# A change to a kernel

A Trainium2 kernel in raw Bass. Each change is traced through the code before it is run; then its result is given, and at the end why.

## The inputs

From the reference program:

~~~python
D_MODEL = 1024
BATCH = 1
SEQ = 512
DEPTH = 1
HEAD_DIM = 64
MIX_WIDTH = D_MODEL
N_GROUPS = 4
GROUP_WIDTH = MIX_WIDTH // N_GROUPS
HEADS_PER_GROUP = GROUP_WIDTH // HEAD_DIM
FOX_HEADS = HEADS_PER_GROUP
MOBA_HEADS = HEADS_PER_GROUP
SB_HEADS = HEADS_PER_GROUP
SWA_HEADS = HEADS_PER_GROUP
SWA_KV_HEADS = SWA_HEADS // 2
SWA_KV_WIDTH = SWA_KV_HEADS * HEAD_DIM
QUERY_BLOCK = 128
MOBA_BLOCK = 256
MOBA_TOPK = 3
MOBA_QUERY_CHUNK = 32
SWA_WINDOW = 128
NUM_BUCKETS = 32
REL_MAX_DISTANCE = 1024
RMS_EPS = 1e-6
FORGET_BIAS_INIT = 2.0
NEG_INF = -1e30
ATTN_SCALE = HEAD_DIM ** -0.5
SPLIT_SIZES = (
    GROUP_WIDTH, GROUP_WIDTH, GROUP_WIDTH, FOX_HEADS, GROUP_WIDTH,
    GROUP_WIDTH, GROUP_WIDTH, GROUP_WIDTH, GROUP_WIDTH,
    GROUP_WIDTH, GROUP_WIDTH, GROUP_WIDTH, GROUP_WIDTH,
    GROUP_WIDTH, SWA_KV_WIDTH, SWA_KV_WIDTH, GROUP_WIDTH,
)
IN_WIDTH = sum(SPLIT_SIZES)
N_NSA_HEADS = 8
N_KV_HEADS = 2
GQA_GROUP = N_NSA_HEADS // N_KV_HEADS
N_BRANCHES = 3
def setup_inputs(seed=0):
    out = dict(first_inputs(seed))
    for name, value in second_inputs(seed + 1).items():
        if name != "x":
            out[name + "_2"] = value
    return out
def setup_inputs(seed=0):
    import zlib
    import numpy as np
    out = dict(_drawn_inputs(seed))
    spreads = {}
    factors = {'norm_gain': 5.256,
     'b_forget': 5.201,
     'fox_qk_gain': 8.0,
     'moba_qk_gain': 8.0,
     'swa_qk_gain': 8.0,
     'sinks': 64.0,
     'rel_bias': 6.99,
     'cmp_pos_k_2': 64.0,
     'gmlp_ln_b_2': 200.0,
     'rel_bias_2': 39.853,
     'norm_mix_pre_2': 8.0,
     'norm_mix_post_2': 21.85,
     'norm_ffn_pre_2': 8.0,
     'norm_ffn_post_2': 25.487,
     'cmp_w1_k_2': 8.0,
     'cmp_w2_k_2': 8.0,
     'cmp_pos_v_2': 8.0,
     'cmp_w1_v_2': 7.229,
     'cmp_w2_v_2': 4.146,
     'gmlp_ln_g_2': 64.0,
     'gmlp_b_s_2': 53.232}
    for name, (base, spread) in spreads.items():
        noise = np.random.default_rng([zlib.crc32(name.encode()), seed]).standard_normal(out[name].shape)
        drawn = base * np.exp(spread * noise) if base else spread * noise
        out[name] = jnp.asarray(drawn.astype(out[name].dtype))
    for name, factor in factors.items():
        out[name] = (out[name] * factor).astype(out[name].dtype)
    return out
~~~

## The kernel

This version passes the check below. Parts that the changes do not touch are left out, as marked.

~~~python
from contextlib import ExitStack
import numpy as np
import concourse.bass as bass
from concourse import mybir
F32 = mybir.dt.float32
F32R = mybir.dt.float32r
BF16 = mybir.dt.bfloat16
ALU = mybir.AluOpType
ACT = mybir.ActivationFunctionType
AX = mybir.AxisListType
P = 128
SEQ = 512
D = 1024
NT = SEQ // P
KD = D // P
HD = 64
EPS = 1e-6
LN_EPS = 1e-5
MASK = -1e30
FLOOR = -1e29
QSCALE = HD ** -0.5
FF = 2816
NCMP = 31
RING = 6
FQ, FV, FG = 0, 512, 772
MQ, MV, MG = 1028, 1540, 1796
SQ_, SV, SG_ = 2052, 2564, 2820
WQ, WG = 3076, 3588
# ... lines 29 to 39 left out
W_OUT = [[(0, 512)], [(512, 512)]]
GU_CHUNKS = FF // 256
DOWN_TILES = FF // P
HALVES = {"out2": (1, 0)}
BY_ROWS = {("out2", 1): 3, ("down", DOWN_TILES - 1): 2}
FULL = [[(3, 0, 4)], [(2, 0, 3), (0, 0, 1)], [(1, 0, 2)]]
BAND = [[(1, 0, 2), (2, 1, 2)], [(3, 2, 2), (0, 0, 1)]]
KEYS = [[0], [1, 3], [2]]
KEY_COLS = {0: 0, 1: 512, 3: 896, 2: 1024}
POS = {3: 0, 2: 1, 0: 2, 1: 3}
def rel_bucket_of(dist, max_distance):
    half = 16
    d = np.maximum(dist, 0)
    ratio = np.log(np.maximum(d, half).astype(np.float32) / np.float32(half)).astype(np.float32)
    large = half + (ratio / np.float32(np.log(max_distance / half)) * np.float32(half)).astype(np.int32)
    return np.where(d < half, d, np.minimum(large, 31))
def one_hot(dist, valid, max_distance):
    out = np.zeros((33, len(dist)), np.float32)
    b = rel_bucket_of(dist, max_distance)
    out[b[valid], np.nonzero(valid)[0]] = 1.0
    out[32, ~valid] = MASK
    return out
def constants():
# ... lines 63 to 67 left out
    return {
        "ident": np.eye(P, dtype=np.float32),
        "tri_ones": np.concatenate([tri, np.ones((P, 384), np.float32)], 1),
        "suffix": np.ascontiguousarray(tri.T),
        "causal": np.where(i[None, :] > i[:, None], np.float32(MASK), np.float32(0)),
        "strict": np.where(i[:, None] >= i[None, :], np.float32(MASK), np.float32(0)),
        "hot_full": one_hot(d_full, d_full >= 0, 1024),
        "hot_band": one_hot(d_band, (d_band >= 0) & (d_band < 128), 1024),
# ... lines 76 to 98 left out
def halves(phase):
    return HALVES.get(phase, (0, 1))
def k_tile(phase, n):
    return 4 * halves(phase)[n // 4] + n % 4
def make_timeline(first, n_slots):
    tl = []
    def hi_lo(s):
        if s + 4 < n_slots:
            tl.append(("split", s + 4))
    def mm(phase, c, n, per=1):
        for j in range(per):
            hi_lo(first[phase, c] + n * per + j)
        tl.append(("mm", phase, c, n))
# ... lines 112 to 118 left out
    def at(tick, *steps):
        queue[tick] += list(steps)
    def softmax_head(tick, name, h, plan, lag_t=2, lag_o=4):
        for g in range(len(plan)):
            at(tick + g, ("S", name, h, g))
            at(tick + g + lag_t, ("T", name, h, g))
            at(tick + g + lag_o, ("O", name, h, g))
    for name, tick in (("fox", 8), ("moba", 24), ("swa", 48)):
        step = 2 if name == "fox" else 1
# ... lines 128 to 149 left out
    def flush(tick, *product):
        def order(step):
            return 0.5 if step[:2] == ("qt", "cmp") else rank[step[0]]
        steps = sorted(queue[tick], key=order)
        tl.extend(x for x in steps if order(x) <= 1)
        if product:
            mm(*product)
            if product[2] == KD - 1:
                tl.append(("ev", *product[:2]))
        tl.extend(x for x in steps if order(x) > 1)
        queue[tick] = []
# ... lines 161 to 304 left out
def hybrid_two_block_kernel(nc, a, c, out):
    groups, first, n_slots = slots_and_groups()
    timeline = make_timeline(first, n_slots)
    nth, seen = {}, {}
    def kind(step):
        k = step[0]
        return {"S": "sc", "Z": "sc", "C": "sc", "CS": "sc", "hidden": "sc", "gm": "sc", "cmpkv": "sc",
                "T": "tr", "F": "tr", "CT": "tr", "qt": "tr", "gm_w": "tr",
                "OS": "o", "O": "o", "CO": "o", "qa": "ms", "gm_a": "ms"}.get(k, k)
    def by_pool(step):
        return step[1] == "in1" and step[3] == 1
    for step in timeline:
        k_ = "gx_pool" if step[0] == "gx" and by_pool(step) else kind(step)
        nth[step] = seen.get(k_, 0)
        seen[k_] = nth[step] + 1
    with ExitStack() as ctx:
        def sem(name):
            return ctx.enter_context(nc.semaphore(name))
        BASE = 16512
        def at(name, kb, shape, dtype=F32):
            return nc.alloc_sbuf_tensor_at(name, [P] + shape, dtype, offset=BASE + int(kb * 1024))
        XT = at("XT", 0, [KD, 2, SEQ], F32R)
        WR = at("WR", 32, [RING, 2, 512], F32R)
        RAW = at("RAW", 56, [2, 4, 512])
        R1 = at("R1", 72, [NT, D])
        R2 = at("R2", 88, [NT, D])
        ident = at("ident_sb", 104, [P])
        identb = at("identb", 104.5, [P], BF16)
        causal = at("causal_sb", 104.75, [P], BF16)
        strict = at("strict_sb", 105, [P], BF16)
        tri = at("tri_sb", 105.25, [512], F32R)
        suffix = at("suffix_sb", 107.25, [P], F32R)
        gain = [at("gain0", 107.75, [D]), at("gain1", 111.75, [D])]
        sq = at("sq", 115.75, [512])
        st = at("st", 117.75, [520])
        lf_parts = at("lf_parts", 117.75 + 520 / 256, [2, 16], F32R)
        cmp_bias = at("cmp_bias", 120, [NT, 8, 32])
        prob = at("prob", 124, [2, 1280])
        squares = at("squares", 124, [NT, 640])[:, :, 0:512]
        squares_gu = at("squares_gu", 134, [2, 1280])
        probT = at("probT", 134, [1280])
        V1 = at("V1", 139, [NT, 896])
        qk_nat = at("qk_nat", 153, [NT, 512])
        qkT1 = at("qkT1", 161, [2, 4, SEQ])
        bias_moba = at("bias_moba", 177, [4, 512])
        bias_swa = at("bias_swa", 185, [4, 256])
        fox_c = at("fox_c", 189, [4, 512])
# ... lines 352 to 356 left out
        hot_cmp = at("hot_cmp", 179, [1024])
        rows = at("rows", 199, [1664])
        stage = at("stage", 197.5, [384])
        V2 = at("V2", 139, [NT, 2, P])
        hot_parts = at("hot_parts", 183, [1024], F32R)
        tab_parts = at("tab_parts", 117.75 + 560 / 256, [16], F32R)
        nat2 = at("nat2", 143, [NT, 512])
# ... lines 364 to 385 left out
        qk_gain = st[:, 4:10]
        pos = st[:, 10:42]
        gmlp_b = st[:, 42:50]
        b_forget = st[:, 50:54]
        sinks = st[:, 54:58]
        ss = st[:, 58:62]
        rr = st[:, 62:66]
        ms8 = st[:, 66:74]
        rr8 = st[:, 74:82]
        lf = st[:, 82:98]
        lf_a = st[:, 98:114]
        lf_u = st[:, 114:130]
        mx = st[:, 130:146]
        nm = st[:, 146:162]
        sm = st[:, 162:178]
        es = st[:, 178:194]
        ri = st[:, 194:210]
        gates = st[:, 210:306]
        g_tmp = st[:, 306:402]
        cm8 = st[:, 402:410]
        cs8 = st[:, 410:418]
        cf8 = st[:, 418:450]
        tab1 = st[:, 450:458]
        tab2 = st[:, 458:466]
        negmu = st[:, 466:470]
        ss_g = st[:, 474:478]
        rr_g = st[:, 478:482]
        ss_a = st[:, 470:474]
        psum = ctx.enter_context(nc.psum_tensor("psum", [P, 8, 512], F32))
        MM = [psum[:, i, :] for i in range(4)]
        SC = [psum[:, 4, :], psum[:, 5, :]]
        TR = psum[:, 6, :]
        OB = psum[:, 7, :]
        XB = [psum[:, 4 + i, :] for i in range(4)]
        WINDOWS = psum[:, 6:8, :].rearrange("p b n -> p (b n)")
        SET = [[psum[:, i, :] for i in range(4)], [psum[:, 4 + i, :] for i in range(4)]]
        rows_d = nc.dram_tensor("rows_scratch", [20, 640], F32, kind="Internal").ap()
        rep_d = nc.dram_tensor("rep_scratch", [20, P, 640], F32, kind="Internal").ap()
        repb_d = nc.dram_tensor("repb_scratch", [4, P, 384], F32, kind="Internal").ap()
        s_x = [sem(f"x_landed{t}") for t in range(NT)]
        s_gain = sem("gain_landed")
        s_const = sem("consts_landed")
# ... lines 428 to 469 left out
        sc_out = sem("scores_out_of_psum")
# ... lines 471 to 483 left out
        tab_out = sem("tables_out")
# ... lines 485 to 496 left out
        def group_cols(phase, chunk):
            return {"in1": CHUNKS1, "out1": W_OUT, "in2": CHUNKS2, "out2": W_OUT}[phase][chunk]
        weights = {"in1": a["w_in"], "out1": a["w_out"], "in2": a["w_in_2"], "out2": a["w_out_2"],
                   "gu": a["w_gate_up_2"], "down": a["w_down_2"]}
        def evac_engine(phase, chunk, t):
            if phase == "out1":
                return "dve"
            return "act" if t % 2 == 0 else "dve"
        ev_count = {}
        n_act = n_dve = 0
        for step in timeline:
# ... lines 508 to 517 left out
        def wait_evacuated(eng, step):
            eng.wait_ge(ev_act, ev_count[step][0])
            eng.wait_ge(ev_dve, ev_count[step][1])
        HEADS = {"fox": (FULL, 4), "moba": (FULL, 4), "swa": (BAND, 4), "slc": (FULL, 8), "win": (FULL, 8)}
        def prev_head(name, h):
            if h:
                return (name, h - 1)
            return {"fox": None, "moba": ("fox", 3), "swa": ("sb", 3), "slc": ("cmp", 3), "win": ("slc", 7)}[name]
        def last_o(head):
            name, h = head
            if name == "sb":
                return ("OS", h)
            if name == "cmp":
                return ("CO", h)
            return ("O", name, h, len(HEADS[name][0]) - 1)
        def head_index(name, h):
            return {"fox": 0, "moba": 4, "swa": 12, "slc": 0, "win": 8}[name] + h
        def segments(plan, g):
            col = 0
            n = sum(len(x) for x in plan[:g])
            for i, j, m in plan[g]:
                yield i, j, m, col, n
                col += m * P
                n += 1
        def width(plan, g):
            return P * sum(m for _, _, m in plan[g])
        GROUP_AT = [0, 512, 1024]
        KINDS1 = {"fox": 0, "moba": 1, "sb": 2, "swa": 3}
        def q_of(name, h):
            e = 64 * (h % 2)
            if name in KINDS1:
                return qkT1[e:e + 64, KINDS1[name] % 2, h // 2, :]
            return qS[:, h, :]
        def k_of(name, h, x=0):
            e = 64 * (h % 2)
            if name in KINDS1:
                return qkT1[e:e + 64, KINDS1[name] % 2, 2 + h // 2, :]
            return kS[0 if name == "slc" else 1][:, x, h // 4, :]
        def v_of(name, h, j):
            if name in ("slc", "win"):
                return V2[:, j, 0 if name == "slc" else 1, :], h // 4
            if name == "swa":
                return V1[:, j, 768:896], h // 2
            lo = 256 * KINDS1[name] + P * (h // 2)
            return V1[:, j, lo:lo + P], h % 2
        def bias_of(name, h, i, m):
            if name == "fox":
                return fox_c[:, h, 0:m * P]
            if name == "moba":
                return bias_moba[:, h, 384 - P * i:512]
            if name == "swa":
                return bias_swa[:, h, 256 - m * P:256]
            return bias_t5[:, h, 384 - P * i:512]
        def q_ready(name):
            return {"slc": ("qt", "q", 3), "win": ("qt", "win", 3)}.get(name, ("qt", name, 3))
        high_index = {}
        for step in timeline:
# ... lines 575 to 577 left out
        for step in timeline:
            if step[0] == "S":
                e_index[step[1:]] = len(e_index) + 1
        def evacuate(eng, phase, ch, t):
            act_ = eng is nc.scalar
            def copy(o, i):
                if phase == "out2":
                    return eng.activation(o, i, ACT.Copy) if act_ else eng.tensor_copy(o, i)
                r = rr[:, t:t + 1]
                return eng.activation(o, i, ACT.Copy, scale=r) if act_ else eng.tensor_scalar(o, i, r, None, ALU.mult)
# ... lines 588 to 604 left out
            elif phase == "in2":
# ... lines 606 to 613 left out
                elif ch == 2:
                    for e in range(2):
                        yield copy(nat2[:, t, 0:256].rearrange("p (g e d) -> p g e d", g=2, e=2)[:, :, e, :],
                                   m[:, 0:128].rearrange("p (g d) -> p g d", g=2))
                    yield copy(V2[:, t, 1, :], m[:, 128:256])
                    yield copy(g_tmp.rearrange("p (c q) -> p c q", q=4)[:, :, POS[t]], m[:, 256:280])
                elif ch == 3:
                    yield copy(zv[:, t, :], m)
                elif ch == 4:
# ... lines 623 to 626 left out
        def wait_bank(eng, phase, ch, t):
            if t < NT - 1:
                eng.wait_ge(bank_full, (NT - 1) * chunk_ends.index(("mm", phase, ch, KD - 1)) + t + 1)
            else:
                eng.wait_ge(w_used, first[phase, ch] + KD)
        def by_dve(step):
            return step[3] == 0
        def take_transposed(eng, step):
            _, name, h, g = step
            w = width(HEADS[name][0], g)
            eng.wait_ge(tr_in, nth[step] + 1)
            prev = prev_head(name, h)
            if prev is not None:
                same = prev[0] in HEADS and HEADS[prev[0]][0] is HEADS[name][0]
                eng.wait_ge(o_in, nth[("O", *prev, g) if same else last_o(prev)] + 1)
            dst, src = probT[:, GROUP_AT[g]:GROUP_AT[g] + w], TR[:, 0:w]
            (eng.activation(dst, src, ACT.Copy) if eng is nc.scalar else eng.tensor_copy(dst, src)).then_inc(tr_out, 1)
        def xt_bank(step):
            _, phase, t, hf = step
            if (phase, hf) in (("in1", 0), ("in1", 1), ("out1", 0), ("out2", 1)):
                return ("mm", (2 * t + hf) % 4 if phase == "in1" else t)
            return ("xb", t % 2 if phase == "in2" else t)
        xt_before, by_bank = {}, {}
        for step in timeline:
# ... lines 651 to 653 left out
        def wait_rows(eng, phase, hf, count):
            eng.wait_ge(count, nth["xt", phase, 3, hf] + 1)
        o_heads = {}
        n_heads = 0
        for step in timeline:
# ... lines 659 to 664 left out
        def _(sp):
            def bcast(dst, src, n):
                return sp.dma_start(dst, src.rearrange("o n -> o n").broadcast_to([P, n]))
            x_v = a["x"].rearrange("o (t p) d -> p (o t) d", p=P)
            raw_count = [0, 0]
            def load_group(g):
# ... lines 671 to 674 left out
                W = weights[phase]
# ... lines 676 to 688 left out
            def load_tables():
                sp.dma_start(tab1[0:32, :], a["rel_bias"]).then_inc(s_tab, 16)
                sp.dma_start(tab2[0:32, :], a["rel_bias_2"]).then_inc(s_tab, 16)
                for name, lo, n in (("hot_full", 0, 640), ("hot_band", 640, 384), ("hot_t5", 1024, 640)):
                    sp.dma_start(hots[0:33, lo:lo + n], c[name]).then_inc(s_tab, 16)
            def small_loads():
                sp.dma_start(tri_raw[:, 0:512], c["tri_ones"]).then_inc(s_const, 16)
                sp.dma_start(tri_raw[:, 512:640], c["suffix"]).then_inc(s_const, 16)
                sp.dma_start(stage[:, 0:128], c["causal"]).then_inc(s_const, 16)
                sp.dma_start(stage[:, 128:256], c["strict"]).then_inc(s_const, 16)
                with nc.allow_non_contiguous_dma(reason="gains as columns: a few hundred words, once"):
                    for n, name in enumerate(("fox_qk_gain", "moba_qk_gain", "swa_qk_gain")):
                        for e in range(2):
                            sp.dma_start(qk_gain[64 * e:64 * e + 64, 2 * n:2 * n + 2],
                                         a[name].rearrange("o j d -> d (o j)")).then_inc(s_const, 16)
                bcast(b_forget, a["b_forget"], 4).then_inc(s_const, 16)
                bcast(sinks, a["sinks"], 4).then_inc(s_const, 16)
            def store_rows():
                sp.wait_ge(tab_out, 4)
                sp.dma_start(rows_d[0:4, 0:640], rows[0:4, 0:640]).then_inc(s_rows, 16)
                sp.dma_start(rows_d[4:8, 0:384], rows[4:8, 640:1024]).then_inc(s_rows, 16)
                sp.dma_start(rows_d[8:16, 0:640], rows[0:8, 1024:1664]).then_inc(s_rows, 16)
            def replicate_rows():
                sp.wait_ge(s_rows, 48)
                for lo, n in ((0, 4), (8, 8)):
                    for h in range(lo, lo + n):
                        sp.dma_start(rep_d[h], rows_d[h:h + 1, :].broadcast_to([P, 640])).then_inc(s_rep, 16)
                for h in range(4):
                    sp.dma_start(repb_d[h], rows_d[4 + h:5 + h, 0:384].broadcast_to([P, 384])).then_inc(s_rep, 16)
            def skewed(dst, rep, h, n, pitch):
                return sp.dma_start(dst, bass.AP(rep.tensor, h * P * pitch + P - 1, [[pitch - 1, P], [1, n]]))
            def load_bias1():
                sp.wait_ge(s_rep, 16 * 16)
                for h in range(4):
                    skewed(bias_moba[:, h, :], rep_d, h, 512, 640).then_inc(s_bias1, 16)
                for h in range(4):
                    skewed(bias_swa[:, h, :], repb_d, h, 256, 384).then_inc(s_bias1, 16)
            def load_bias2():
                sp.wait_ge(tr_in, nth["F", 3, 2] + 1)
                sp.wait_ge(sp_done, 4)
                for h in range(8):
                    skewed(bias_t5[:, h, :], rep_d, 8 + h, 512, 640).then_inc(s_bias2, 16)
            def load_hot_cmp():
                sp.wait_ge(sc_out, nth["S", "moba", 3, 2] + 1)
                sp.dma_start(hot_cmp[0:33, :], c["hot_cmp"]).then_inc(s_cmp, 16)
            def load_x_again():
                sp.wait_ge(sc_in, nth["S", "swa", 3, 1] + 1)
                sp.dma_start(x_again[:, :, :], x_v).then_inc(s_xa, 16)
            def load_w1(which):
                if which == "k":
                    wait_evacuated(sp, ("ev", "out1", 1))
                else:
                    sp.wait_ge(sc_in, nth["hidden", 0] + 1)
                src = a[f"cmp_w1_{which}_2"]
                sp.dma_start(w1[:, :, :], src.rearrange("o (m p) f -> p (o m) f", p=P)).then_inc(s_w1, 16)
            def load_small2():
                for e in range(2):
                    sp.dma_start(w2k[:, :, 64 * e:64 * e + 64],
                                 a["cmp_w2_k_2"].rearrange("o (f p) d -> p (o f) d", p=P)).then_inc(s_small2, 16)
                sp.dma_start(w2v[:, :, :], a["cmp_w2_v_2"].rearrange("o (f p) d -> p (o f) d", p=P)).then_inc(s_small2, 16)
                with nc.allow_non_contiguous_dma(reason="position rows as columns, once"):
                    for n, name in enumerate(("cmp_pos_k_2", "cmp_pos_v_2")):
                        v = a[name].rearrange("o (m e) d -> e d (o m)", e=2)
                        for e in range(2):
                            sp.dma_start(pos[64 * e:64 * e + 64, 16 * n:16 * n + 16], v[e]).then_inc(s_small2, 16)
                    sp.dma_start(gmlp_b, a["gmlp_b_s_2"].rearrange("o g t -> t (o g)")).then_inc(s_small2, 16)
            def load_gmlp():
                sp.wait_ge(w_used, first["in2", 4] + KD)
                sp.dma_start(ws_nat[:, :, :], a["gmlp_w_s_2"].rearrange("o g t s -> t (o g) s")).then_inc(s_gm_in, 16)
                bcast(ln_g[:, :], a["gmlp_ln_g_2"], 512).then_inc(s_gm_in, 16)
                bcast(ln_b[:, :], a["gmlp_ln_b_2"], 512).then_inc(s_gm_in, 16)
            def load_gain(n, name, pre):
                if pre is not None:
                    sp.wait_ge(pre[0], pre[1])
                bcast(gain[n][:, :], a[name], D).then_inc(s_gain, 16)
# ... lines 764 to 798 left out
        def _(pe):
            def product(outp, stationary, moving, start, stop):
                for n, (x, y) in enumerate(((0, 0), (0, 1), (1, 0))):
                    last = pe.matmul(outp, stationary(x), moving(y), start=start and n == 0, stop=stop and n == 2)
                return last
            def distance_rows():
                pe.wait_ge(s_tab, 80)
                pe.wait_ge(setup_dve, 1)
                for n, (bank, table) in enumerate(((SC[0], tab1), (SC[1], tab1), (TR, tab2), (OB, tab2))):
                    lo, hi = (0, 512, 1024, 1536, 1664)[n:n + 2]
                    pe.matmul(bank[0:8, 0:hi - lo], table[0:33, :], hots[0:33, lo:hi], start=True, stop=True).then_inc(tab_done, 1)
            def wait_tr(step):
                if nth[step]:
                    pe.wait_ge(tr_out, nth[step])
                else:
                    pe.wait_ge(tab_out, 3)
            def wait_sc(step):
                if nth[step] >= 2:
                    pe.wait_ge(sc_out, nth[step] - 1)
            for step in timeline:
# ... lines 819 to 994 left out
                elif what == "O":
# ... lines 996 to 1012 left out
                    for i, j, m, col, n in segments(plan, g):
                        for b in range(m):
                            at_ = GROUP_AT[g] + col + b * P
                            last = pe.matmul(OB[:, P * n:P * n + P], probT[:, at_:at_ + P], v_of(name, h, j + b)[0],
                                             start=b == 0, stop=b == m - 1)
                    last.then_inc(o_in, 1)
                elif what == "Z":
                    _, h, g = step
# ... lines 1021 to 1122 left out
        def _(act):
            link_n = [0]
            def link(ins):
                link_n[0] += 1
                ins.then_inc(a_chain, 1)
                act.wait_ge(a_chain, link_n[0])
# ... lines 1129 to 1135 left out
            for step in timeline:
# ... lines 1137 to 1156 left out
                elif what == "qt" and step[1] in ("q", "slc", "win"):
# ... lines 1158 to 1165 left out
                    else:
                        if name == "slc" and t == 0:
                            act.wait_ge(sc_in, nth["hidden", 1] + 1)
                        last = act.activation(kS[0 if name == "slc" else 1][:, 0, :, tok],
                                              TR[:, 0:256].rearrange("p (g n) -> p g n", g=2), ACT.Copy)
                    last.then_inc(high_done, 1)
                elif what == "sqa":
                    t = step[1]
                    if t == 0:
                        wait_evacuated(act, ("ev", "out2", 0))
                        act.wait_ge(tr_in, seen["tr"])
                    act.activation(squares[:, t, :], R1[:, t, 0:512], ACT.Square, accum_out=ss_a[:, t:t + 1]).then_inc(sqa_done, 1)
                elif what == "sq":
                    _, name, t = step
# ... lines 1180 to 1243 left out
                elif what == "logf":
                    act.wait_ge(lf_pre, 1)
                    link(act.activation(lf_a, lf_a, ACT.Exp))
                    act.activation(lf_a, lf_a, ACT.Ln, bias=1.0).then_inc(lf_act, 1)
                elif what == "S":
                    _, name, h, g = step
                    plan = HEADS[name][0]
                    act.wait_ge(sc_out, nth[step] + 1)
                    hi = head_index(name, h)
                    buf = prob[:, hi % 2, GROUP_AT[g]:GROUP_AT[g] + width(plan, g)]
                    sl = 4 * (hi % 4)
                    for i, j, m, col, n in segments(plan, g):
                        last = act.activation(buf[:, col:col + m * P], buf[:, col:col + m * P], ACT.Exp,
                                              bias=nm[:, sl + n:sl + n + 1], accum_out=sm[:, sl + n:sl + n + 1])
                        if name == "swa":
                            last = act.activation(es[:, sl + n:sl + n + 1], nm[:, sl + n:sl + n + 1], ACT.Exp, bias=sinks[:, h:h + 1])
                    last.then_inc(e_done, 1)
                elif what == "sp":
                    h = step[1]
                    act.wait_ge(sp_abs, h + 1)
                    link(act.activation(soft[:, :], soft[:, :], ACT.Exp))
                    act.activation(soft[:, :], soft[:, :], ACT.Ln, bias=1.0).then_inc(sp_ln, 1)
                elif what == "F":
                    _, h, g = step
# ... lines 1268 to 1300 left out
                elif what == "act":
# ... lines 1302 to 1305 left out
                    if kt >= 8:
                        act.wait_ge(w_used, first["down", kt - 8] + 2)
                    act.activation(XT[:, kt % 8, 0, :], actT[:, kt, :], ACT.Copy).then_inc(act_hi, 1)
        @block.vector
        def _(dve):
            link_n = [0]
            def link(ins):
                link_n[0] += 1
                ins.then_inc(v_chain, 1)
                dve.wait_ge(v_chain, link_n[0])
            dve.memset(half, -0.5)
            dve.memset(tab1[32:33, :], 1.0)
            dve.memset(tab2[32:33, :], 1.0).then_inc(setup_dve, 1)
            dve.sem_inc(setup_dve, 1)
            def setup():
                dve.wait_ge(s_const, 16 * 12)
                dve.wait_ge(s_ident, 16)
                dve.tensor_copy(identb[:, :], ident[:, :])
                dve.tensor_copy(causal[:, :], stage[:, 0:128])
                dve.tensor_copy(tri[:, :], tri_raw[:, 0:512])
                dve.tensor_copy(suffix[:, :], tri_raw[:, 512:640])
                dve.tensor_copy(strict[:, :], stage[:, 128:256])
                for n in range(3):
                    last = dve.tensor_scalar(qk_gain[:, 2 * n:2 * n + 1], qk_gain[:, 2 * n:2 * n + 1], QSCALE, None, ALU.mult)
                last.then_inc(setup_dve, 1)
                dve.wait_ge(setup_dve, 3)
            for step in timeline:
                what = step[0]
                if what == "rows_out":
                    for n, bank in enumerate((SC[0], SC[1], TR, OB)):
                        lo, hi = (0, 512, 1024, 1536, 1664)[n:n + 2]
                        dve.wait_ge(tab_done, n + 1)
                        dve.tensor_copy(rows[0:8, lo:hi], bank[0:8, 0:hi - lo]).then_inc(tab_out, 1)
                if step == ("ev", "in1", 0):
                    setup()
                if step == ("gx", "in2", 0, 0):
                    dve.wait_ge(s_cmp, 16)
                    dve.wait_ge(sc_in, nth["S", "swa", 3, 1] + 1)
                    dve.tensor_copy(hot_parts[0:33, :], hot_cmp[0:33, :])
                    link(dve.tensor_copy(tab_parts[0:33, 0:8], tab2[0:33, :]))
                    dve.tensor_tensor(tab_parts[0:33, 8:16], tab2[0:33, :], tab_parts[0:33, 0:8].bitcast(F32),
                                      ALU.subtract).then_inc(hot_r, 1)
                if what == "gx" and not by_pool(step):
                    _, phase, t, hf = step
# ... lines 1350 to 1455 left out
                elif what == "qt":
# ... lines 1457 to 1488 left out
                    else:
                        dve.wait_ge(high_done, high_index[step])
                        v = kS[0 if name == "slc" else 1][:, :, :, tok]
                        last = dve.tensor_tensor(v[:, 1], TR[:, 0:256].rearrange("p (g n) -> p g n", g=2), v[:, 0].bitcast(F32), ALU.subtract)
                    last.then_inc(tr_out, 1)
                elif what == "logf":
                    wait_evacuated(dve, ("ev", "in1", 1))
                    link(dve.tensor_tensor(lf_u.rearrange("p (t h) -> p t h", h=4), lf_u.rearrange("p (t h) -> p t h", h=4),
                                           b_forget.unsqueeze(1).broadcast_to([P, 4, 4]), ALU.add))
                    dve.scalar_tensor_tensor(out=lf_a, in0=lf_u, scalar=-1.0, in1=lf_u, op0=ALU.mult, op1=ALU.min).then_inc(lf_pre, 1)
                    dve.wait_ge(lf_pre, 1)
                    link(dve.tensor_scalar(lf_u, lf_u, -1.0, 0.0, ALU.mult, ALU.max))
                    dve.wait_ge(lf_act, 1)
                    link(dve.tensor_tensor(lf, lf_u, lf_a, ALU.add))
                    link(dve.tensor_copy(lf_parts[:, 0, :], lf))
                    dve.tensor_tensor(lf_parts[:, 1, :], lf, lf_parts[:, 0, :].bitcast(F32), ALU.subtract).then_inc(lf_done, 1)
                elif what == "C":
                    h = step[1]
                    dve.wait_ge(sc_in, nth[step] + 1)
                    dve.tensor_copy(fox_c[:, h, :], SC[nth[step] % 2]).then_inc(sc_out, 1)
                elif what == "S":
                    _, name, h, g = step
                    plan = HEADS[name][0]
# ... lines 1512 to 1524 left out
                    elif name in ("moba", "win") and h < 2:
                        dve.wait_ge(tr_in, nth["T", "fox" if name == "moba" else "slc", HEADS["fox" if name == "moba" else "slc"][1] - 2 + h, g] + 1)
                    else:
                        dve.wait_ge(tr_in, nth["T", name, h - 2, g] + 1)
# ... lines 1529 to 1532 left out
                    if name == "fox" and g == 0:
                        dve.wait_ge(sc_out, nth["C", h] + 1)
                    first_n = None
                    for i, j, m, col, n in segments(plan, g):
                        first_n = n if first_n is None else first_n
                        last = dve.tensor_tensor_reduce(buf[:, col:col + m * P], SC[nth[step] % 2][:, col:col + m * P],
                                                        bias_of(name, h, i, m), 1.0, -3e38, ALU.add, ALU.max,
                                                        mx[:, sl + n:sl + n + 1])
                    link(last)
                    ns = slice(sl + first_n, sl + n + 1)
                    if name == "swa":
                        dve.tensor_scalar(nm[:, ns], mx[:, ns], sinks[:, h:h + 1], -1.0, ALU.max, ALU.mult).then_inc(sc_out, 1)
                    else:
                        dve.tensor_scalar(nm[:, ns], mx[:, ns], -1.0, None, ALU.mult).then_inc(sc_out, 1)
                elif what == "T" and by_dve(step):
                    take_transposed(dve, step)
                elif what == "O":
# ... lines 1550 to 1552 left out
                        continue
                    sl = 4 * (head_index(name, h) % 4)
                    dve.wait_ge(o_in, nth[step] + 1)
                    if name == "swa":
                        link(dve.tensor_tensor(sm[:, sl:sl + 4], sm[:, sl:sl + 4], es[:, sl:sl + 4], ALU.add))
                    link(dve.reciprocal(ri[:, sl:sl + 4], sm[:, sl:sl + 4]))
                    if name in ("slc", "win"):
                        gc = 4 * (3 * h + (1 if name == "slc" else 2))
                        link(dve.tensor_tensor(ri[:, sl:sl + 4], ri[:, sl:sl + 4], gates[:, gc:gc + 4], ALU.mult))
                    for gg in range(len(plan)):
                        for i, j, m, col, n in segments(plan, gg):
                            at_ = P * n + HD * v_of(name, h, 0)[1]
                            src = OB[:, at_:at_ + HD]
                            f = ri[:, sl + n:sl + n + 1]
                            if name in ("slc", "win"):
                                dst = R1[:, i, HD * h:HD * h + HD]
                                last = dve.scalar_tensor_tensor(out=dst, in0=src, scalar=f, in1=dst, op0=ALU.mult, op1=ALU.add)
                            else:
                                lo = 256 * KINDS1[name] + HD * h
                                last = dve.tensor_scalar(R2[:, i, lo:lo + HD], src, f, None, ALU.mult)
                    last.then_inc(o_out, 1)
                elif what == "Z":
                    _, h, g = step
# ... lines 1576 to 1580 left out
                    else:
                        dve.wait_ge(a_done, 3 * (h - 2) + g + 1)
                    dve.tensor_copy(prob[:, h % 2, lo:lo + w], SC[nth[step] % 2][:, 0:w]).then_inc(sc_out, 1)
                elif what == "sp":
                    h = step[1]
# ... lines 1586 to 1649 left out
                elif what == "CS":
# ... lines 1651 to 1656 left out
                    link(dve.tensor_tensor(p3, parts[:, :, 0, :], cmp_bias[:, i, :, :], ALU.add))
                    dve.tensor_tensor(p3, p3, parts[:, :, 1, :], ALU.add).then_inc(sc_out, 1)
                    dve.wait_ge(sc_out, nth[step] + 1)
                    link(dve.tensor_reduce(cm8, p3, AX.X, ALU.max))
                    link(dve.tensor_scalar(cm8, cm8, FLOOR, None, ALU.max))
                    dve.tensor_tensor(p3, p3, cm8.unsqueeze(2).broadcast_to([P, 8, 32]), ALU.subtract).then_inc(cs_sub, 1)
                elif what == "CS_b":
                    i = step[1]
                    p3 = prob[:, 0, 256 * i:256 * i + 256].rearrange("p (h n) -> p h n", h=8)
                    dve.wait_ge(cs_exp, i + 1)
                    link(dve.tensor_reduce(cs8, p3, AX.X, ALU.add))
                    link(dve.tensor_scalar(cs8, cs8, 1e-30, None, ALU.max))
                    link(dve.reciprocal(cs8, cs8))
                    gv = gates.rearrange("p (h b q) -> p h b q", h=8, b=3)[:, :, 0, POS[i]]
                    link(dve.tensor_tensor(cf8[:, 8 * i:8 * i + 8], cs8, gv, ALU.mult))
                elif what == "CT":
                    i = step[1]
                    dve.wait_ge(tr_in, nth[step] + 1)
                    dve.wait_ge(o_in, nth["CO", i - 1] + 1 if i else nth[last_o(("swa", 3))] + 1)
                    dve.tensor_copy(probT[:, 0:256], TR[:, 0:256]).then_inc(tr_out, 1)
                elif what == "CO":
                    i = step[1]
# ... lines 1679 to 1782 left out
_INS = [
# ... lines 1784 to 1788 left out
def kernel(**inputs):
# ... lines 1790 to 1793 left out
    for name in _INS:
        v = np.ascontiguousarray(inputs[name])
        arrays[f"in_{name}_dram"] = v
        args[name] = nc.dram_tensor(f"in_{name}_dram", v.shape, mybir.dt.from_np(v.dtype), kind="ExternalInput").ap()
    for name, v in constants().items():
        arrays[f"const_{name}_dram"] = v
        consts[name] = nc.dram_tensor(f"const_{name}_dram", v.shape, mybir.dt.from_np(v.dtype), kind="ExternalInput").ap()
    out = nc.dram_tensor("out_0_dram", (1, SEQ, D), F32, kind="ExternalOutput").ap()
# ... lines 1802 to 1805 left out
~~~

## The check

Each version is built for the chip and then run in the instruction-level simulator with its race detector on. The run must end, and the outputs must be finite and agree with the reference within bounds. A version can fail by a data race, a semaphore race, a deadlock, NaN or inf, wrong values, a read of memory that it has not written, or a refusal by the build. The simulator fills memory that was never written with NaN and refuses most reads of bytes that still belong to an earlier tile.

## Change 1, to the kernel above

~~~diff
--- before.py
+++ after.py
@@ -46,7 +46,6 @@
 BAND = [[(1, 0, 2), (2, 1, 2)], [(3, 2, 2), (0, 0, 1)]]
 KEYS = [[0], [1, 3], [2]]
 KEY_COLS = {0: 0, 1: 512, 3: 896, 2: 1024}
-POS = {3: 0, 2: 1, 0: 2, 1: 3}
 def rel_bucket_of(dist, max_distance):
     half = 16
     d = np.maximum(dist, 0)
@@ -69,7 +68,7 @@
         "ident": np.eye(P, dtype=np.float32),
         "tri_ones": np.concatenate([tri, np.ones((P, 384), np.float32)], 1),
         "suffix": np.ascontiguousarray(tri.T),
-        "causal": np.where(i[None, :] > i[:, None], np.float32(MASK), np.float32(0)),
+        "causal": np.where(i[None, :] > i[:, None], np.float32(-MASK), np.float32(0)),
         "strict": np.where(i[:, None] >= i[None, :], np.float32(MASK), np.float32(0)),
         "hot_full": one_hot(d_full, d_full >= 0, 1024),
         "hot_band": one_hot(d_band, (d_band >= 0) & (d_band < 128), 1024),
@@ -344,6 +343,7 @@
         squares_gu = at("squares_gu", 134, [2, 1280])
         probT = at("probT", 134, [1280])
         V1 = at("V1", 139, [NT, 896])
+        ones_up = at("ones_up", 105.75, [25600])
         qk_nat = at("qk_nat", 153, [NT, 512])
         qkT1 = at("qkT1", 161, [2, 4, SEQ])
         bias_moba = at("bias_moba", 177, [4, 512])
@@ -387,7 +387,7 @@
         pos = st[:, 10:42]
         gmlp_b = st[:, 42:50]
         b_forget = st[:, 50:54]
-        sinks = st[:, 54:58]
+        minus_sinks = st[:, 54:58]
         ss = st[:, 58:62]
         rr = st[:, 62:66]
         ms8 = st[:, 66:74]
@@ -395,9 +395,7 @@
         lf = st[:, 82:98]
         lf_a = st[:, 98:114]
         lf_u = st[:, 114:130]
-        mx = st[:, 130:146]
         nm = st[:, 146:162]
-        sm = st[:, 162:178]
         es = st[:, 178:194]
         ri = st[:, 194:210]
         gates = st[:, 210:306]
@@ -560,6 +558,15 @@
                 return V1[:, j, 768:896], h // 2
             lo = 256 * KINDS1[name] + P * (h // 2)
             return V1[:, j, lo:lo + P], h % 2
+        def ones_and_v(name, h, j):
+            words = (139 * 1024 - 108288) // 4
+            if name in ("slc", "win"):
+                at_ = words + 2 * P * j + (0 if name == "slc" else P) + HD * (h // 4)
+            elif name == "swa":
+                at_ = words + 896 * j + 768 + HD * (h // 2)
+            else:
+                at_ = words + 896 * j + 256 * KINDS1[name] + HD * h
+            return ones_up[:, 0:2 * at_].rearrange("p (x n) -> p x n", x=2)[:, :, 0:HD]
         def bias_of(name, h, i, m):
             if name == "fox":
                 return fox_c[:, h, 0:m * P]
@@ -616,7 +623,7 @@
                         yield copy(nat2[:, t, 0:256].rearrange("p (g e d) -> p g e d", g=2, e=2)[:, :, e, :],
                                    m[:, 0:128].rearrange("p (g d) -> p g d", g=2))
                     yield copy(V2[:, t, 1, :], m[:, 128:256])
-                    yield copy(g_tmp.rearrange("p (c q) -> p c q", q=4)[:, :, POS[t]], m[:, 256:280])
+                    yield copy(g_tmp.rearrange("p (c q) -> p c q", q=4)[:, :, t], m[:, 256:280])
                 elif ch == 3:
                     yield copy(zv[:, t, :], m)
                 elif ch == 4:
@@ -702,7 +709,7 @@
                             sp.dma_start(qk_gain[64 * e:64 * e + 64, 2 * n:2 * n + 2],
                                          a[name].rearrange("o j d -> d (o j)")).then_inc(s_const, 16)
                 bcast(b_forget, a["b_forget"], 4).then_inc(s_const, 16)
-                bcast(sinks, a["sinks"], 4).then_inc(s_const, 16)
+                bcast(minus_sinks, a["sinks"], 4).then_inc(s_const, 16)
             def store_rows():
                 sp.wait_ge(tab_out, 4)
                 sp.dma_start(rows_d[0:4, 0:640], rows[0:4, 0:640]).then_inc(s_rows, 16)
@@ -1013,8 +1020,8 @@
                     for i, j, m, col, n in segments(plan, g):
                         for b in range(m):
                             at_ = GROUP_AT[g] + col + b * P
-                            last = pe.matmul(OB[:, P * n:P * n + P], probT[:, at_:at_ + P], v_of(name, h, j + b)[0],
-                                             start=b == 0, stop=b == m - 1)
+                            last = pe.matmul(OB[:, P * i:P * i + P].rearrange("p (x n) -> p x n", x=2), probT[:, at_:at_ + P],
+                                             ones_and_v(name, h, j + b), start=b == 0, stop=b == m - 1)
                     last.then_inc(o_in, 1)
                 elif what == "Z":
                     _, h, g = step
@@ -1167,7 +1174,7 @@
                         if name == "slc" and t == 0:
                             act.wait_ge(sc_in, nth["hidden", 1] + 1)
                         last = act.activation(kS[0 if name == "slc" else 1][:, 0, :, tok],
-                                              TR[:, 0:256].rearrange("p (g n) -> p g n", g=2), ACT.Copy)
+                                              TR[:, 0:256].rearrange("p (g n) -> p g n", g=2), ACT.Copy, scale=-1.0)
                     last.then_inc(high_done, 1)
                 elif what == "sqa":
                     t = step[1]
@@ -1254,9 +1261,10 @@
                     sl = 4 * (hi % 4)
                     for i, j, m, col, n in segments(plan, g):
                         last = act.activation(buf[:, col:col + m * P], buf[:, col:col + m * P], ACT.Exp,
-                                              bias=nm[:, sl + n:sl + n + 1], accum_out=sm[:, sl + n:sl + n + 1])
+                                              bias=nm[:, sl + n:sl + n + 1], scale=-1.0)
                         if name == "swa":
-                            last = act.activation(es[:, sl + n:sl + n + 1], nm[:, sl + n:sl + n + 1], ACT.Exp, bias=sinks[:, h:h + 1])
+                            last = act.activation(es[:, sl + i:sl + i + 1], minus_sinks[:, h:h + 1], ACT.Exp,
+                                                  bias=nm[:, sl + n:sl + n + 1], scale=-1.0)
                     last.then_inc(e_done, 1)
                 elif what == "sp":
                     h = step[1]
@@ -1325,8 +1333,9 @@
                 dve.tensor_copy(tri[:, :], tri_raw[:, 0:512])
                 dve.tensor_copy(suffix[:, :], tri_raw[:, 512:640])
                 dve.tensor_copy(strict[:, :], stage[:, 128:256])
+                dve.tensor_scalar(minus_sinks, minus_sinks, -1.0, None, ALU.mult)
                 for n in range(3):
-                    last = dve.tensor_scalar(qk_gain[:, 2 * n:2 * n + 1], qk_gain[:, 2 * n:2 * n + 1], QSCALE, None, ALU.mult)
+                    last = dve.tensor_scalar(qk_gain[:, 2 * n:2 * n + 1], qk_gain[:, 2 * n:2 * n + 1], -QSCALE, None, ALU.mult)
                 last.then_inc(setup_dve, 1)
                 dve.wait_ge(setup_dve, 3)
             for step in timeline:
@@ -1335,7 +1344,7 @@
                     for n, bank in enumerate((SC[0], SC[1], TR, OB)):
                         lo, hi = (0, 512, 1024, 1536, 1664)[n:n + 2]
                         dve.wait_ge(tab_done, n + 1)
-                        dve.tensor_copy(rows[0:8, lo:hi], bank[0:8, 0:hi - lo]).then_inc(tab_out, 1)
+                        dve.tensor_scalar(rows[0:8, lo:hi], bank[0:8, 0:hi - lo], -1.0, None, ALU.mult).then_inc(tab_out, 1)
                 if step == ("ev", "in1", 0):
                     setup()
                 if step == ("gx", "in2", 0, 0):
@@ -1489,7 +1498,8 @@
                     else:
                         dve.wait_ge(high_done, high_index[step])
                         v = kS[0 if name == "slc" else 1][:, :, :, tok]
-                        last = dve.tensor_tensor(v[:, 1], TR[:, 0:256].rearrange("p (g n) -> p g n", g=2), v[:, 0].bitcast(F32), ALU.subtract)
+                        last = dve.scalar_tensor_tensor(out=v[:, 1], in0=TR[:, 0:256].rearrange("p (g n) -> p g n", g=2), scalar=-1.0,
+                                                        in1=v[:, 0].bitcast(F32), op0=ALU.mult, op1=ALU.subtract)
                     last.then_inc(tr_out, 1)
                 elif what == "logf":
                     wait_evacuated(dve, ("ev", "in1", 1))
@@ -1505,7 +1515,7 @@
                 elif what == "C":
                     h = step[1]
                     dve.wait_ge(sc_in, nth[step] + 1)
-                    dve.tensor_copy(fox_c[:, h, :], SC[nth[step] % 2]).then_inc(sc_out, 1)
+                    dve.tensor_scalar(fox_c[:, h, :], SC[nth[step] % 2], -1.0, None, ALU.mult).then_inc(sc_out, 1)
                 elif what == "S":
                     _, name, h, g = step
                     plan = HEADS[name][0]
@@ -1536,14 +1546,13 @@
                     for i, j, m, col, n in segments(plan, g):
                         first_n = n if first_n is None else first_n
                         last = dve.tensor_tensor_reduce(buf[:, col:col + m * P], SC[nth[step] % 2][:, col:col + m * P],
-                                                        bias_of(name, h, i, m), 1.0, -3e38, ALU.add, ALU.max,
-                                                        mx[:, sl + n:sl + n + 1])
-                    link(last)
-                    ns = slice(sl + first_n, sl + n + 1)
+                                                        bias_of(name, h, i, m), 1.0, 3e38, ALU.add, ALU.min,
+                                                        nm[:, sl + n:sl + n + 1])
                     if name == "swa":
-                        dve.tensor_scalar(nm[:, ns], mx[:, ns], sinks[:, h:h + 1], -1.0, ALU.max, ALU.mult).then_inc(sc_out, 1)
-                    else:
-                        dve.tensor_scalar(nm[:, ns], mx[:, ns], -1.0, None, ALU.mult).then_inc(sc_out, 1)
+                        link(last)
+                        ns = slice(sl + first_n, sl + n + 1)
+                        last = dve.tensor_scalar(nm[:, ns], nm[:, ns], minus_sinks[:, h:h + 1], None, ALU.min)
+                    last.then_inc(sc_out, 1)
                 elif what == "T" and by_dve(step):
                     take_transposed(dve, step)
                 elif what == "O":
@@ -1553,23 +1562,23 @@
                         continue
                     sl = 4 * (head_index(name, h) % 4)
                     dve.wait_ge(o_in, nth[step] + 1)
+                    parts = OB.rearrange("p (i x d) -> p i x d", i=NT, x=2)
+                    sums = parts[:, :, 0, 0]
                     if name == "swa":
-                        link(dve.tensor_tensor(sm[:, sl:sl + 4], sm[:, sl:sl + 4], es[:, sl:sl + 4], ALU.add))
-                    link(dve.reciprocal(ri[:, sl:sl + 4], sm[:, sl:sl + 4]))
+                        link(dve.tensor_tensor(ri[:, sl:sl + 4], sums, es[:, sl:sl + 4], ALU.add))
+                        sums = ri[:, sl:sl + 4]
+                    link(dve.reciprocal(ri[:, sl:sl + 4], sums))
                     if name in ("slc", "win"):
                         gc = 4 * (3 * h + (1 if name == "slc" else 2))
                         link(dve.tensor_tensor(ri[:, sl:sl + 4], ri[:, sl:sl + 4], gates[:, gc:gc + 4], ALU.mult))
-                    for gg in range(len(plan)):
-                        for i, j, m, col, n in segments(plan, gg):
-                            at_ = P * n + HD * v_of(name, h, 0)[1]
-                            src = OB[:, at_:at_ + HD]
-                            f = ri[:, sl + n:sl + n + 1]
-                            if name in ("slc", "win"):
-                                dst = R1[:, i, HD * h:HD * h + HD]
-                                last = dve.scalar_tensor_tensor(out=dst, in0=src, scalar=f, in1=dst, op0=ALU.mult, op1=ALU.add)
-                            else:
-                                lo = 256 * KINDS1[name] + HD * h
-                                last = dve.tensor_scalar(R2[:, i, lo:lo + HD], src, f, None, ALU.mult)
+                        for i in range(NT):
+                            dst = R1[:, i, HD * h:HD * h + HD]
+                            last = dve.scalar_tensor_tensor(out=dst, in0=parts[:, i, 1, :], scalar=ri[:, sl + i:sl + i + 1], in1=dst,
+                                                            op0=ALU.mult, op1=ALU.add)
+                    else:
+                        lo = 256 * KINDS1[name] + HD * h
+                        last = dve.tensor_tensor(R2[:, :, lo:lo + HD], parts[:, :, 1, :],
+                                                 ri[:, sl:sl + 4].unsqueeze(2).broadcast_to([P, NT, HD]), ALU.mult)
                     last.then_inc(o_out, 1)
                 elif what == "Z":
                     _, h, g = step
@@ -1667,7 +1676,7 @@
                     link(dve.tensor_reduce(cs8, p3, AX.X, ALU.add))
                     link(dve.tensor_scalar(cs8, cs8, 1e-30, None, ALU.max))
                     link(dve.reciprocal(cs8, cs8))
-                    gv = gates.rearrange("p (h b q) -> p h b q", h=8, b=3)[:, :, 0, POS[i]]
+                    gv = gates.rearrange("p (h b q) -> p h b q", h=8, b=3)[:, :, 0, i]
                     link(dve.tensor_tensor(cf8[:, 8 * i:8 * i + 8], cs8, gv, ALU.mult))
                 elif what == "CT":
                     i = step[1]
~~~

### Trace

1. The hunks, in order.
- `POS` deleted.
- `causal` constant becomes +1e30.
- `ones_up` added at 105.75 KiB, 25600 words.
- `sinks` view renamed `minus_sinks`; `mx` and `sm` removed.
- `ones_and_v` added.
- Gate column `POS[t]` becomes `t`.
- Sinks DMA goes to `minus_sinks`.
- O matmuls: bank 7, columns by `i`, moving operand ones plus V.
- `kS` high part gets scale -1.0.
- ScalarE S: scale -1.0, no accumulator, `es` by `i`.
- Setup negates `minus_sinks`; q gains get `-QSCALE`.
- `rows` copies negated.
- `kS` low part rewritten.
- `fox_c` negated.
- VectorE S: minimum straight into `nm`, one link dropped outside swa.
- VectorE O: sums from PSUM, scaling by `i`.
- `cf8` gate indexed by `i`.

2. Names. The printed readers of `POS` are the `g_tmp` copy and `gv`, both changed. `mx`, `sm` and `sinks` have no printed reader left. Left-out lines cannot be checked for these names.

3. Are the mask signs consistent? The S score is to be negated, so every additive term must be negated. `rows` multiplies the bank by -1.0, giving +1e30 for masked distances in `bias_moba`, `bias_swa` and `bias_t5`. `fox_c` depends on h and the key column only: `fox_c[:, h, 0:m * P]` is the same for every i, so the diagonal mask cannot be inside it. That mask must come in with the scores from `causal`, now +1e30, and is not negated again. The PE lines that add `causal` are left out. `strict` stays negative and belongs with the non-negated sb path. 1e30 in bf16 is finite.

4. Products. Columns 0, 2, 4 of `qk_gain` get -0.125 for fox, moba and swa; the k columns 1, 3, 5 keep their sign. So q·k is negated once. For slc and win the gains do not apply; `kS` high is -T rounded, and the low part is T·(-1) - high, the remainder of -T. Their sum is -T, and `qS`, which cmp may share, is untouched. The cmp bias uses `tab2` through `tab_parts`, not `rows`, so `CS` stays positive and its maximum stays right.

5. Softmax in S. The reduction starts at 3e38 with min, so `nm` = min(-s) = -max(s). The exponential is exp(-1·(-s) + nm) = exp(s - max). Masked entries give exp(-1e30 + nm) = 0. For swa, `nm` = min(nm, -sink) = -max(max s, sink), and `es` = exp(sink + nm). Every row holds its diagonal key, so no row is fully masked.

6. Does writing `nm` earlier race with ScalarE? The slot is `sl = 4*(hi%4)`. For moba h=0, hi=4, sl=0, the last reader is fox h=0. The VectorE wait is for T of fox head 2, group g, which the PE issues in order well after the fox 0 transposes that consumed ScalarE's results. For slc and win the reuse is likewise four heads back or from a finished phase. Within a head, `nm[n]` columns are distinct. That closes the reuse.

7. Does removing `link(last)` expose anything? Outside swa no later VectorE instruction of the step reads `nm`. `last.then_inc(sc_out, 1)` is on the final reduce. With group 1 of FULL there are two reduces, n=1 and n=2; the VectorE queue is strict FIFO by the Trainium skill's PSUM page. The old `link(last)` also sat on the final reduce alone, so the earlier reduces were covered by queue order then too. In swa the link remains, covering the `nm` read. `sc_out` still rises by one per step, and `link_n` counts the links issued.

8. `minus_sinks`. DMA count: 2+2+6+2 = 12, matching `wait_ge(s_const, 16 * 12)`. The in-place negation follows that wait and precedes the gain op that raises `setup_dve` to 3. VectorE itself waits for 3. ScalarE first reads it after a swa `sc_out`, later on VectorE. Closed.

9. `ones_up` addresses. 105.75 KiB is 0.5 KiB past `tri` at 105.25, word 128 of 512, where `tri_ones` holds 384 ones. Words 0 to 63 read ones, exact in float32r. The V base is (142336 - 108288)/4 = 8512 words.
- fox h=0 j=0: at_=8512, V1 word 0.
- sb is not served. moba h=3 j=2: 8512+1792+256+192 = 10752, V1[:, 2, 448:512], equal to the old lo 384 plus 64.
- swa h=3 j=3: 8512+2688+768+64 = 12032; twice is 24064, below 25600, and the step fits 16 bits.
- win h=7 j=3: 8512+768+128+64 = 9472, V2[:, 3, 1, 64:128].
The tensor ends at 16512+210688 = 227200 bytes, below 229376. `rearrange` makes the step equal at_, and dim 0 stays the partition, as the SBUF page requires.

10. Who writes those ones before PE reads? `setup` copies `tri` before ("ev", "in1", 0) on VectorE; PE reads in O follow `probT` evacuations that depend on VectorE's S work after that. The copy is ordered. Does something overwrite `tri` before slc and win? Every printed alias of a later phase starts at 115.75 KiB or above; lines 364 to 385 are left out, so this stays open, with no printed line against it.

11. Matmul output. `OB[:, P*i:P*i+P]` has 128 columns viewed [2, 64]; moving is [128, 2, 64], also 128 columns, float32 with float32 `probT`. FULL visits i = 3, 2, 0, 1; BAND visits 1, 2, 3, 0: each once, so bank 7 is fully written. Each accumulation chain closes before the next `start`. The next start clears bits over the bank but not data, as the PSUM page says, and no closed chain accumulates again.

12. VectorE O. `parts[:, :, 0, 0]` is [128, 4] with step 128, one PSUM input. For swa the sum goes to `ri` by link, then an in-place reciprocal by link. `es` is indexed by i, as are sums and `ri`. The broadcast product reads one PSUM and one SBUF input and writes R2 [128, 4, 64]. For slc the gate columns are now by i, in `g_tmp` order t, and `gv` takes column i. The three users agree. VectorE waits `o_in` for the last group, and `o_out` is raised on the last reader, so the bank is held until every read, the sums included, is over. ScalarE's `es` is complete through T and O.

13. ScalarE and VectorE operands. The `rows` and `fox_c` operations read one PSUM tensor with an immediate, legal. `scalar_tensor_tensor` for `kS` takes TR from PSUM and `v[:, 0]` from SBUF after `high_done`.

14. Weighing. Signs, indices, addresses and orderings agree wherever printed. The riskiest access is the ones half of `ones_up`, closed by the `tri` copy in `setup` and the 128-word offset. Remaining doubt lies in unseen uses of `causal` and unseen overlays of `tri`. The forecast is a pass.

Verdict before the run: it passes the check (chance of passing: 84 in 100).

### Result

The version read memory that it had not written, or went out of bounds.

~~~text
RuntimeError: Attempt to read data for sbuf tensor ones_up_71 (id: 28) accessed memory that's potentially conflicting with
  - tri_sb_58 (line 324, 
~~~

## Trying a fix

The message refuses a read through `ones_up_71` because the bytes conflict with `tri_sb_58`, allocated at line 324; it is cut there, so any further names are lost. `ones_up` starts at 105.75 KiB, inside `tri` (105.25 to 107.25). `ones_and_v` therefore reads words 0 to 63, which `setup` wrote through `tri`, not through `ones_up`. Steps 9 and 10 checked address and order, but not which tensor the bytes belong to. The added `ones_up` line set it off. The same slip sits in its second half: word 8512 onwards is written through `V1`, later `V2`. A repair must read each operand through the tensor that wrote it. One access pattern cannot span two tensors, so each product becomes two chains: ones from `tri[:, 128:192]`, then the 64 columns that `v_of` names. Reallocating everything under one wide tensor would touch more, including left-out overlays.

~~~diff
--- before.py
+++ after.py
@@ -344,5 +344,4 @@
         probT = at("probT", 134, [1280])
         V1 = at("V1", 139, [NT, 896])
-        ones_up = at("ones_up", 105.75, [25600])
         qk_nat = at("qk_nat", 153, [NT, 512])
         qkT1 = at("qkT1", 161, [2, 4, SEQ])
@@ -559,13 +558,9 @@
             lo = 256 * KINDS1[name] + P * (h // 2)
             return V1[:, j, lo:lo + P], h % 2
-        def ones_and_v(name, h, j):
-            words = (139 * 1024 - 108288) // 4
-            if name in ("slc", "win"):
-                at_ = words + 2 * P * j + (0 if name == "slc" else P) + HD * (h // 4)
-            elif name == "swa":
-                at_ = words + 896 * j + 768 + HD * (h // 2)
-            else:
-                at_ = words + 896 * j + 256 * KINDS1[name] + HD * h
-            return ones_up[:, 0:2 * at_].rearrange("p (x n) -> p x n", x=2)[:, :, 0:HD]
+        def ones_or_v(x, name, h, j):
+            if x == 0:
+                return tri[:, P:P + HD].bitcast(F32)
+            v, e = v_of(name, h, j)
+            return v[:, HD * e:HD * e + HD]
         def bias_of(name, h, i, m):
             if name == "fox":
@@ -1019,8 +1014,10 @@
                             wait_evacuated(pe, ("ev", "in2", 2))
                     for i, j, m, col, n in segments(plan, g):
-                        for b in range(m):
-                            at_ = GROUP_AT[g] + col + b * P
-                            last = pe.matmul(OB[:, P * i:P * i + P].rearrange("p (x n) -> p x n", x=2), probT[:, at_:at_ + P],
-                                             ones_and_v(name, h, j + b), start=b == 0, stop=b == m - 1)
+                        for x in range(2):
+                            lo = P * i + HD * x
+                            for b in range(m):
+                                at_ = GROUP_AT[g] + col + b * P
+                                last = pe.matmul(OB[:, lo:lo + HD], probT[:, at_:at_ + P],
+                                                 ones_or_v(x, name, h, j + b), start=b == 0, stop=b == m - 1)
                     last.then_inc(o_in, 1)
                 elif what == "Z":
~~~

Every moving operand is now read through its writer, so the refusal goes, for `V1` and `V2` as well. The ones chain stops before the V chain starts; that start clears bits, not data, so the sums survive. `o_in` still rises once per group, on the last matmul. The bitcast keeps both operands fp32. What remains is whether a left-out tensor reuses `tri` before slc and win, and any sign or order fault the refusal hid. Chance of passing: 82 in 100.

The patched version passed the check.

The run confirms that reading the ones through `tri` and V through `V1` or `V2` removes the refusal, and that the left-out lines hold no second fault that this check sees; it was not run on a chip. The patch removes what the check refused and adds no wait. The products still read the same bytes, now through the tensors that wrote them, so it satisfies the check's rule on ownership and mends no fault that a chip is shown to meet. It gives up the single product for ones and V: a FULL head issues 20 O matmuls instead of 10, a BAND head 14 instead of 7. The sums still come from PE. No other printed place needs mending.

## Why change 1 failed

The deciding rule is the check's own: most reads, this matmul's among them, are refused while their bytes belong to another tensor, whatever the address and value. Before the change the O product took V through `v_of`, a view of the tensor that had been written, and took no ones, since ScalarE summed through `accum_out`. At the reported read a chip would likely see the right bytes, as word 128 of `tri_ones` onward is 1.0; this was not run.

The trace in hindsight. Step 10 stopped short. It asked "Who writes those ones before PE reads?" and answered "The copy is ordered", which settles order at an address but not the allocation under which the bytes were written. Step 9 did the same for V, calling the words "V1 word 0" and "V2[:, 3, 1, 64:128]" without treating the different name as a fault. Step 14 repeats the omission in calling the ones half "closed by the `tri` copy in `setup`". The address sums themselves recount correctly.

Step 10 left open whether a later tensor reuses `tri` before slc and win. The patched version reads `tri` there and passes, so the simulator met no such reuse.

To carry over. When a change reads through a tensor laid over other allocations, check for each range it reads that the last write went through that same allocation, since this simulator refuses most reads where it did not, even where address and value are right.
